# A change to a kernel

A Trainium2 kernel in Tile. Each change is traced through the code before it is run; then its result is given, and at the end why.

## The inputs

From the reference program:

~~~python
D_MODEL = 1024
BATCH = 1
SEQ = 1024
DEPTH = 1
DEC_BATCH = 8
DEC_SEQ = 1
PAST_LEN = 512
PAGE_SIZE = 128
HEAD_DIM = 64
N_HEADS_A = (D_MODEL // 2) // HEAD_DIM
D_A = N_HEADS_A * HEAD_DIM
D_B = D_MODEL // 4
D_C = D_MODEL // 4
D_MIX = D_A + D_B + D_C
D_IN = 3 * D_A + 2 * D_B + D_C
DILATED = ((128, 1), (512, 4), (2048, 16))
WINDOW_MAX = 2048
BLK = 128
CONV_WIDTH = 31
POOL_WINDOWS = (2, 4, 8, 16)
POOL_GROUP = D_C // len(POOL_WINDOWS)
POOL_PREFIX = max(POOL_WINDOWS) - 1
NUM_BUCKETS = 32
MAX_EXACT = NUM_BUCKETS // 2
REL_MAX_DIST = WINDOW_MAX
D_FF = ((8 * D_MODEL // 3 + 255) // 256) * 256
EPS = 1e-6
NEG_INF = -1e30
kernel_name = 'hybrid_dilated_conv_pool_decoder_step'
_drawn_inputs = setup_inputs
def setup_inputs(seed: int = 0) -> dict:
    key = jax.random.key(seed)
    ks = jax.random.split(key, 32)
    f32 = jnp.float32
    def nrm(k, shape, scale):
        return jax.random.normal(k, shape, f32) * scale
    w_buf = min(WINDOW_MAX, PAST_LEN)
    return {
        'x_prompt': nrm(ks[0], (BATCH, SEQ, D_MODEL), 1.0),
        'x_sample': nrm(ks[1], (DEC_BATCH, DEC_SEQ, D_MODEL), 1.0),
        'cache_attn_k': nrm(ks[2], (DEPTH, DEC_BATCH, w_buf, N_HEADS_A, HEAD_DIM), 1.0),
        'cache_attn_v': nrm(ks[3], (DEPTH, DEC_BATCH, w_buf, N_HEADS_A, HEAD_DIM), 1.0),
        'cache_conv': nrm(ks[4], (DEPTH, DEC_BATCH, CONV_WIDTH - 1, D_B), 0.5),
        'cache_pool': nrm(ks[5], (DEPTH, DEC_BATCH, POOL_PREFIX, D_C), 1.0),
        'rel_bias': nrm(ks[6], (NUM_BUCKETS, N_HEADS_A), 0.5),
        'g_ffn1': 1.0 + nrm(ks[7], (DEPTH, D_MODEL), 0.05),
        'w_ffn1_gu': nrm(ks[8], (DEPTH, D_MODEL, 2 * D_FF), D_MODEL ** -0.5),
        'w_ffn1_down': nrm(ks[9], (DEPTH, D_FF, D_MODEL), D_FF ** -0.5),
        'g_mix': 1.0 + nrm(ks[10], (DEPTH, D_MODEL), 0.05),
        'w_in': nrm(ks[11], (DEPTH, D_MODEL, D_IN), D_MODEL ** -0.5),
        'g_q': 1.0 + nrm(ks[12], (DEPTH, HEAD_DIM), 0.05),
        'g_k': 1.0 + nrm(ks[13], (DEPTH, HEAD_DIM), 0.05),
        'conv_w': nrm(ks[14], (DEPTH, CONV_WIDTH, D_B), CONV_WIDTH ** -0.5),
        'conv_b': nrm(ks[15], (DEPTH, D_B), 0.02),
        'conv_ln_g': 1.0 + nrm(ks[16], (DEPTH, D_B), 0.05),
        'conv_ln_b': nrm(ks[17], (DEPTH, D_B), 0.02),
        'conv_pw': nrm(ks[18], (DEPTH, D_B, D_B), D_B ** -0.5),
        'pool_w': nrm(ks[19], (DEPTH, len(POOL_WINDOWS), POOL_GROUP, POOL_GROUP), POOL_GROUP ** -0.5),
        'pool_scale': 1.0 + nrm(ks[20], (DEPTH, D_C), 0.1),
        'w_out': nrm(ks[21], (DEPTH, D_MIX, D_MODEL), D_MIX ** -0.5),
        'g_ffn2': 1.0 + nrm(ks[22], (DEPTH, D_MODEL), 0.05),
        'w_ffn2_gu': nrm(ks[23], (DEPTH, D_MODEL, 2 * D_FF), D_MODEL ** -0.5),
        'w_ffn2_down': nrm(ks[24], (DEPTH, D_FF, D_MODEL), D_FF ** -0.5),
    }
def setup_inputs(seed=0):
    import zlib
    import numpy as np
    out = dict(_drawn_inputs(seed))
    spreads = {}
    factors = {'g_q': 8.0, 'conv_b': 5.749, 'conv_ln_g': 3.266, 'conv_ln_b': 8.0, 'g_ffn2': 3.114}
    for name, (base, spread) in spreads.items():
        noise = np.random.default_rng([zlib.crc32(name.encode()), seed]).standard_normal(out[name].shape)
        drawn = base * np.exp(spread * noise) if base else spread * noise
        out[name] = __import__('jax').numpy.asarray(drawn.astype(out[name].dtype))
    for name, factor in factors.items():
        out[name] = (out[name] * factor).astype(out[name].dtype)
    return out
~~~

## The kernel

This version passes the check below. Parts that the changes do not touch are left out, as marked.

~~~python
import math
import numpy as np
import concourse.bass as bass
import concourse.tile as tile
from concourse import mybir
F32 = mybir.dt.float32
F32R = mybir.dt.float32r
AF = mybir.ActivationFunctionType
ALU = mybir.AluOpType
PSUM = bass.MemoryType.PSUM
DRAM = bass.MemoryType.DRAM
P = 128
D = 1024
KT = D // P
SEQ = 1024
NS = 8
T = SEQ + NS
CW = T // 3
CH = [slice(i * CW, (i + 1) * CW) for i in range(3)]
FF = 2816
NF = FF // P
PAST = 512
EPS = 1e-6
NEG = -1e30
NEAR = list(range(PAST - 128, PAST))
FAR = list(range(0, PAST - 128, 4))
# ... lines 27 to 32 stand in the diff
                  / np.float32(math.log(128)) * np.float32(16)).astype(np.int32)
    return np.where(d < 16, d, np.minimum(large, 31))
def _count(d):
    return ((d >= 0) & (d <= 128)) * 1 + ((d >= 0) & (d <= 512) & (d % 4 == 0)) + ((d >= 0) & (d % 16 == 0))
def _rows(d):
    d = np.asarray(d)
    m = np.zeros((33, d.size), np.float32)
    c = _count(d)
    ok = d >= 0
    m[_bucket(np.maximum(d, 0))[ok], np.arange(d.size)[ok]] = 1.0
    m[32] = np.where(c > 0, np.log(np.maximum(c, 1)), NEG).astype(np.float32)
    return m
def _constants():
    out = {}
    e = np.zeros((P, 3, P), np.float32)
    e[:, 0] = np.eye(P)
    e[:, 1] = 1.0 / D
# ... lines 50 to 71 stand in the diff
            w = WINDOWS[2 * t + q]
            pc[q * 64:(q + 1) * 64, t, 0] = 1.0 / w
            pc[q * 64:(q + 1) * 64, t, 1:] = w / np.minimum(w, np.arange(16) + 1.0)
    out["c_pool"] = pc
    return out
VEC = {}
def _layout(i):
    a = {k: np.asarray(v) for k, v in i.items()}
    o = _constants()
    x = np.concatenate([a["x_prompt"][0], a["x_sample"][:, 0]], axis=0).T
    o["x"] = x.reshape(KT, P, 3, CW).transpose(2, 1, 0, 3)
    for n in "12":
        w = a[f"w_ffn{n}_gu"][0].reshape(KT, P, 2, NF, P)
        o[f"wgu{n}"] = w.transpose(3, 2, 1, 0, 4).reshape(NF, 2, P, D)
        o[f"wdn{n}"] = a[f"w_ffn{n}_down"][0].reshape(NF, P, D)
    w = a["w_in"][0]
    o["win"] = w.reshape(KT, P, 18, P).transpose(2, 1, 0, 3).reshape(18, P, D)
    o["wv"] = w[:, 1024:1536].reshape(2, 4, P, 2, 256).transpose(3, 0, 2, 1, 4).reshape(2, 2, P, D)
    o["wout"] = a["w_out"][0].reshape(KT, P, 8, P).transpose(2, 1, 0, 3).reshape(8, P, D)
    pw = a["conv_pw"][0].reshape(2, P, 256).transpose(1, 0, 2).reshape(P, 512)
    pl = np.zeros((P, 2, P), np.float32)
    for g in range(4):
        q = g % 2
        pl[q * 64:(q + 1) * 64, g // 2, q * 64:(q + 1) * 64] = a["pool_w"][0, g]
    o["wsm"] = np.concatenate([pw, pl.reshape(P, 256)], axis=1)
    cols = []
    VEC.clear()
    def put(name, m):
        VEC[name] = sum(c.shape[1] for c in cols)
        cols.append(m)
    put("g1", a["g_ffn1"][0].reshape(KT, P).T)
    put("gm", a["g_mix"][0].reshape(KT, P).T)
    put("g2", a["g_ffn2"][0].reshape(KT, P).T)
    put("gq", np.tile(a["g_q"][0], 2)[:, None])
    put("gk", np.tile(a["g_k"][0], 2)[:, None])
    put("cw", a["conv_w"][0].reshape(31, 2, P).transpose(2, 1, 0).reshape(P, 62))
    put("cb", a["conv_b"][0].reshape(2, P).T)
    put("lg", a["conv_ln_g"][0].reshape(2, P).T)
    put("lb", a["conv_ln_b"][0].reshape(2, P).T)
# ... lines 111 to 118 stand in the diff
    cv = cv.reshape(8, PAST, 512)
    o["cv"] = cv[:, keys]
    o["cconv"] = a["cache_conv"][0].transpose(2, 0, 1).reshape(2, P, 8, 30)
    o["cpool"] = a["cache_pool"][0].transpose(2, 0, 1).reshape(2, P, 8, 15)
    return {k: np.ascontiguousarray(v) for k, v in o.items()}
OUTS = {
    "yT": (D, T), "kT": (512, T), "vN": (T, 512),
    "convp": (256, 30), "convs": (256, 8, 30), "poolp": (256, 15), "pools": (256, 8, 15),
}
class Trunk:
    def __init__(self, tc, io):
        self.tc, self.nc, self.io = tc, tc.nc, io
# ... lines 131 to 146 stand in the diff
        return self.psp.tile([P, 512], F32, tag="ps", name="ps")
    def s2(self):
        return self.s2p.tile([P, 1024], F32, tag="s2", name="s2")
    def hi(self, out, src):
        self.nc.scalar.activation(out, src, AF.Copy)
    def lo(self, out, src, hi, eng=None):
        (eng or self.nc.vector).tensor_tensor(out, src, hi.bitcast(F32), op=ALU.subtract)
    def unit(self, src, eng=None, n=D):
        nc = self.nc
        raw = self.wrp.tile([P, D], F32, tag="wr", name="wr")
        nc.sync.dma_start(raw[:, :n], src)
        hi = self.whp.tile([P, D], F32R, tag="wh", name="whi")
        lo = self.whp.tile([P, D], F32R, tag="wh", name="wlo")
        self.hi(hi[:, :n], raw[:, :n])
        self.lo(lo[:, :n], raw[:, :n], hi[:, :n], eng)
        return hi, lo
    def mm3(self, out, pairs):
        mm = self.nc.tensor.matmul
        n = len(pairs)
        for i, (wh, wl, xh, xl) in enumerate(pairs):
            mm(out, wh, xh, start=i == 0, stop=False)
            mm(out, wh, xl, start=False, stop=False)
            mm(out, wl, xh, start=False, stop=i == n - 1)
# ... lines 170 to 207 stand in the diff
        gu_w, dn_w, hm = {}, {}, {}
        def load_gu(f):
            if f < NF:
                gu_w[f] = [self.unit(wgu[f, s]) for s in range(2)]
        def gu(f):
            w = gu_w.pop(f)
            mh, ml = self.pg("mh", F32R), self.pg("ml", F32R)
            for c in range(3):
                pg, pu = self.ps(), self.ps()
# ... lines 217 to 224 stand in the diff
        def down(gi):
            fs = [2 * gi, 2 * gi + 1]
            order = [(d, c) for d in range(KT) for c in range(3)]
            if gi == G - 1:
                order = [(d, c) for c in range(3) for d in range(KT)]
            for d, c in order:
                ps = self.s2()[:, :CW]
                col = slice(d * P, (d + 1) * P)
# ... lines 233 to 238 stand in the diff
            gu(2 * gi)
            load_gu(2 * gi + 2)
            if gi:
                down(gi - 1)
# ... lines 243 to 248 stand in the diff
        self.h = h = [self.pg(f"h{k}") for k in range(KT)]
        self.mat = cst.tile([P, 3, P], F32, name="mat")
# ... lines 251 to 256 stand in the diff
        for c in range(3):
            for k in range(KT):
# ... lines 259 to 269 stand in the diff
        self.mix = self.mixer()
        h = [self.pg(f"h{k}") for k in range(KT)]
        for k in range(KT):
            nc.scalar.dma_start(h[k][:, :T], hd[k])
        mh, ml = self.mix
        for d in range(KT):
            hi, lo = self.unit(io["wout"][d])
            for c in range(3):
                ps = self.ps()[:, :CW]
                self.mm3(ps, [(hi[:, k * P:(k + 1) * P], lo[:, k * P:(k + 1) * P], mh[k][:, CH[c]], ml[k][:, CH[c]])
                              for k in range(KT)])
# ... lines 281 to 303 stand in the diff
        nc.scalar.dma_start(onehot2[0:33, 0:128], io["c_rel"][:, 1024:1152])
        rows = self.pg("rows")
        rows2 = self.t("rows2")
        for i in range(2):
            ps = self.ps()
            nc.tensor.matmul(ps[0:8, :], rel[:, 0:8], onehot[0:33, i * 512:(i + 1) * 512], start=True, stop=True)
            nc.vector.tensor_copy(rows[0:8, i * 512:(i + 1) * 512], ps[0:8, :])
        ps = self.ps()
        nc.tensor.matmul(ps[0:8, 0:128], rel[:, 0:8], onehot2[0:33, 0:128], start=True, stop=True)
        nc.vector.tensor_copy(rows2[0:8, 0:128], ps[0:8, 0:128])
        rd = self.dr.tile([8, 1152], F32, name="rd")
        nc.scalar.dma_start(rd[:, 0:1024], rows[0:8, 0:1024])
        nc.scalar.dma_start(rd[:, 1024:1152], rows2[0:8, 0:128])
        zd = []
        for i in range(8):
            z = self.dr.tile([P, 1168], F32, name=f"zd{i}")
            nc.scalar.dma_start(bass.AP(z.tensor, z.offset, [[1153, P], [1, 1151]]),
                                bass.AP(rd.tensor, rd.offset + i * 1152, [[0, P], [1, 1151]]))
# ... lines 322 to 331 stand in the diff
            x = self.pg(f"cx{t}")
            nc.gpsimd.memset(x[:, 0:16], 0.0)
            w = self.unit(win[16 + t], nc.gpsimd)
# ... lines 335 to 341 stand in the diff
            cx.append(x)
        for t in range(2):
            g = self.pg(f"glu{t}")
            nc.gpsimd.memset(g[:, 0:30], 0.0)
            wg = self.unit(win[14 + t], nc.gpsimd)
            wv = self.unit(win[12 + t], nc.gpsimd)
            for c in range(3):
                pg, pv = self.ps()[:, :CW], self.ps()[:, :CW]
# ... lines 350 to 356 stand in the diff
            nc.scalar.dma_start(io["convs"][t * P:(t + 1) * P], ext[t][0][:, :, 1:31])
# ... lines 358 to 365 stand in the diff
            x = self.pg(f"qk{t}")
# ... lines 367 to 375 stand in the diff
                next(conv, None)
                next(conv, None)
# ... lines 378 to 387 stand in the diff
            for i in range(9):
                tok = slice(i * P, (i + 1) * P) if i < 8 else slice(T - P, T)
                ps = self.ps()[:, 0:256]
                mm = nc.tensor.matmul
                for k in range(KT):
                    s = slice((k % 4) * 256, (k % 4 + 1) * 256)
                    wh, wl = ws[k // 4]
                    mm(ps, self.xh[k][:, tok], wh[:, s], start=k == 0, stop=False)
# ... lines 396 to 404 stand in the diff
        for i in range(8):
            nc.scalar.dma_start(io["vN"][i * P:(i + 1) * P], vt[i // 2][:, i % 2, :])
        nc.scalar.dma_start(io["vN"][SEQ:T], vs[120:128])
# ... lines 408 to 419 stand in the diff
        mh, ml = [], []
        self.attention(qk, vt, zd, smp, mh, ml)
        for x in late:
            xh, xl = self.pg("mixh", F32R), self.pg("mixl", F32R)
            for c in range(3):
                self.hi(xh[:, CH[c]], x[:, CH[c]])
                self.lo(xl[:, CH[c]], x[:, CH[c]], xh[:, CH[c]], nc.gpsimd)
            mh.append(xh)
            ml.append(xl)
        return mh, ml
    def pool_windows(self, t, x, pe, poolc):
        nc = self.nc
        g = nc.gpsimd
        n = 16 + SEQ
        s = [x]
        cur = x
        for w in (1, 2, 4, 8)[:2 + 2 * t]:
            nxt = self.pg("win")
            g.memset(nxt[:, 0:16], 0.0)
            g.tensor_tensor(nxt[:, 16:n], cur[:, 16:n], cur[:, 16 - w:n - w], op=ALU.add)
            s.append(nxt)
            cur = nxt
        out = self.pg("pooled")
        for q in range(2):
            w = WINDOWS[2 * t + q]
            src = s[2 * t + q + 1]
            sl = slice(q * 64, (q + 1) * 64)
            nc.vector.tensor_tensor(src[sl, 16:32], src[sl, 16:32], poolc[sl, t, 1:17], op=ALU.mult)
            nc.vector.scalar_tensor_tensor(out[sl, 0:SEQ], src[sl, 16:n], poolc[sl, t, 0:1], x[sl, 16:n],
                                           op0=ALU.mult, op1=ALU.subtract)
            red = self.t("red")
            nc.vector.tensor_reduce(red[sl, 0:8], pe[sl, :, 16 - w:16], op=ALU.add, axis=mybir.AxisListType.X)
            nc.vector.scalar_tensor_tensor(out[sl, SEQ:T], red[sl, 0:8], poolc[sl, t, 0:1], pe[sl, :, 15],
                                           op0=ALU.mult, op1=ALU.subtract)
        return out
    def conv_taps(self, glu, ext):
        nc = self.nc
        self.cy = []
        for t in range(2):
            y = self.pg(f"cy{t}")
            self.cy.append(y)
            prod = self.t("cprod")
            cw = VEC["cw"] + 31 * t
            pv = prod[:, 0:248].rearrange("p (b j) -> p b j", j=31)
            nc.gpsimd.tensor_tensor(pv, ext[t], self.vec[:, cw:cw + 31].unsqueeze(1).to_broadcast([P, 8, 31]),
                                    op=ALU.mult)
            red = self.t("cred")
            nc.vector.tensor_reduce(red[:, 0:8], pv, op=ALU.add, axis=mybir.AxisListType.X)
            nc.vector.tensor_scalar(y[:, SEQ:T], red[:, 0:8], self.v("cb", t), None, op0=ALU.add)
            for j in range(31):
                src = glu[t][:, j:j + SEQ]
                if j == 0:
                    nc.vector.tensor_scalar(y[:, 0:SEQ], src, self.v("cw", 31 * t), self.v("cb", t),
                                            op0=ALU.mult, op1=ALU.add)
                else:
                    nc.vector.scalar_tensor_tensor(y[:, 0:SEQ], src, self.v("cw", 31 * t + j), y[:, 0:SEQ],
                                                   op0=ALU.mult, op1=ALU.add)
                yield
    def conv_tail(self):
        nc, io = self.nc, self.io
        wsm = self.unit(io["wsm"][:, 0:512], nc.gpsimd, 512)
        y = self.cy
        z = [(self.pg("zh", F32R), self.pg("zl", F32R)) for _ in range(2)]
        for c in range(3):
            ps = self.ps()[:, :CW]
            for t in range(2):
                nc.tensor.matmul(ps, self.mat[:, 2, :], y[t][:, CH[c]], start=t == 0, stop=t == 1)
            sq = []
            for t in range(2):
                nc.vector.tensor_tensor(y[t][:, CH[c]], y[t][:, CH[c]], ps, op=ALU.subtract)
                s = self.t("sq")
                nc.scalar.activation(s, y[t][:, CH[c]], AF.Square)
                sq.append(s)
            ps = self.ps()[:, :CW]
            for t in range(2):
                nc.tensor.matmul(ps, self.mat[:, 2, :], sq[t], start=t == 0, stop=t == 1)
            sd, r = self.t("sd"), self.t("r")
            nc.scalar.activation(sd, ps, AF.Sqrt, bias=self.eps)
            nc.vector.reciprocal(r, sd)
            for t in range(2):
                yy = y[t][:, CH[c]]
                nc.vector.scalar_tensor_tensor(yy, yy, self.v("lg", t), r, op0=ALU.mult, op1=ALU.mult)
        for c in range(3):
            for t in range(2):
                yy = y[t][:, CH[c]]
                nc.scalar.activation(yy, yy, AF.Silu, bias=self.v("lb", t))
                self.hi(z[t][0][:, CH[c]], yy)
                self.lo(z[t][1][:, CH[c]], yy, z[t][0][:, CH[c]])
            for m in range(2):
                ps = self.ps()[:, :CW]
                self.mm3(ps, [(wsm[0][:, k * 256 + m * P:k * 256 + (m + 1) * P],
                               wsm[1][:, k * 256 + m * P:k * 256 + (m + 1) * P],
                               z[k][0][:, CH[c]], z[k][1][:, CH[c]]) for k in range(2)])
                nc.scalar.activation(y[m][:, CH[c]], ps, AF.Copy)
        return y
    def pool_tail(self, pooled):
        nc, io = self.nc, self.io
        w = self.unit(io["wsm"][:, 512:768], nc.gpsimd, 256)
        for t in range(2):
            dh, dl = self.pg("dh", F32R), self.pg("dl", F32R)
            self.hi(dh[:, 0:T], pooled[t][:, 0:T])
            self.lo(dl[:, 0:T], pooled[t][:, 0:T], dh[:, 0:T], nc.gpsimd)
            for c in range(3):
                ps = self.ps()[:, :CW]
                col = slice(t * P, (t + 1) * P)
                self.mm3(ps, [(w[0][:, col], w[1][:, col], dh[:, CH[c]], dl[:, CH[c]])])
# ... lines 526 to 588 stand in the diff
        ident = self.mat[:, 0, :]
        mm = nc.tensor.matmul
        pair = {}
        def prep(p):
            q, k = qk[p], qk[4 + p]
            qs = [self.pg("qs", F32R) for _ in range(2)]
            k2 = [self.pg("k2", F32R) for _ in range(2)]
            kl = self.pg("kl", F32R)
            for e in range(2):
                a = slice(e * 64, (e + 1) * 64)
                o = slice((1 - e) * 64, (2 - e) * 64)
                self.hi(qs[e][a, 0:SEQ], q[a, 0:SEQ])
                self.lo(qs[e][o, 0:SEQ], q[a, 0:SEQ], qs[e][a, 0:SEQ])
                self.hi(k2[e][a, 0:SEQ], k[a, 0:SEQ])
                self.hi(k2[e][o, 0:SEQ], k[a, 0:SEQ])
                self.lo(kl[a, 0:SEQ], k[a, 0:SEQ], k2[e][a, 0:SEQ])
            bt = []
            for e in range(2):
                b = self.whp.tile([P, D], F32, tag="wh", name="bias")
                z = zd[2 * p + e]
                nc.sync.dma_start(b, bass.AP(z.tensor, z.offset + 127, [[1152, P], [1, D]]))
                bt.append(b)
            pair[p] = (qs, k2, kl, bt)
        def scores(p, i):
            qs, k2, kl, bt = pair[p]
            n = (i + 1) * P
            qc = slice(i * P, (i + 1) * P)
            out = []
            for e in range(2):
                a = slice(e * 64, (e + 1) * 64)
                S = self.s2()
                nn = max(n, 256)
                cuts = [(0, nn)] if nn <= 512 else [(0, 512), (512, max(nn, 768))]
                for c0, c1 in cuts:
                    mm(S[:, c0:c1], qs[e][:, qc], k2[e][:, c0:c1], start=True, stop=False)
                    mm(S[:, c0:c1], qs[e][a, qc], kl[a, c0:c1], start=False, stop=True)
                out.append(S)
            res = []
            for e in range(2):
                pt = self.pg("p")
                st = self.small()
                nc.vector.tensor_tensor_reduce(pt[:, 0:n], out[e][:, 0:n], bt[e][:, 896 - i * P:1024], scale=-1.0,
                                               scalar=3e38, op0=ALU.add, op1=ALU.min, accum_out=st[:, 0:1])
                nc.scalar.activation(pt[:, 0:n], pt[:, 0:n], AF.Exp, bias=st[:, 0:1], scale=-1.0,
                                     accum_out=st[:, 1:2])
                nc.vector.reciprocal(st[:, 2:3], st[:, 1:2])
                dg = self.t("dg")
                nc.gpsimd.tensor_scalar(dg[:, 0:P], ident, st[:, 2:3], None, op0=ALU.mult)
                res.append((pt, dg))
            return res
        def values(p, i, res, O):
            n = i + 1
            pts = []
            for e in range(2):
                pt, dg = res[e]
                pT = self.pg("pT")
                for j0 in range(0, n, 4):
                    js = range(j0, min(n, j0 + 4))
                    ps = self.ps()
                    for j in js:
                        mm(ps[:, (j - j0) * P:(j - j0 + 1) * P], pt[:, j * P:(j + 1) * P], dg[:, 0:P],
                           start=True, stop=True)
# ... lines 651 to 653 left out
                    else:
                        nc.scalar.activation(pT[:, j0 * P:j0 * P + w], ps[:, 0:w], AF.Copy)
                pts.append(pT)
            qc = slice((i % 4) * P, (i % 4 + 1) * P)
            for j in range(n):
                for e in range(2):
                    a = slice(e * 64, (e + 1) * 64)
                    hc = (2 * p + e) * 64
                    mm(O[a, qc], vt[j // 2][:, j % 2, hc:hc + 64], pts[e][:, j * P:(j + 1) * P],
                       start=j == 0, stop=j == n - 1)
            if i == 3:
                mh.append(self.pg("mixh", F32R))
                ml.append(self.pg("mixl", F32R))
                self.hi(mh[p][:, SEQ:T], smp[:, p, :])
                self.lo(ml[p][:, SEQ:T], smp[:, p, :], mh[p][:, SEQ:T])
            if i % 4 == 3:
                col = slice((i - 3) * P, (i + 1) * P)
                self.hi(mh[p][:, col], O)
                self.lo(ml[p][:, col], O, mh[p][:, col])
# ... lines 673 to 675 left out
        O = None
        for n, (p, i) in enumerate(steps):
            nxt = None
            if i == 2 and p < 3:
                prep(p + 1)
            if n + 1 < len(steps):
                nxt = scores(*steps[n + 1])
            if i % 4 == 0:
                O = self.ps()
            values(p, i, res, O)
            res = nxt
    def small(self):
        return self.tmp.tile([P, 4], F32, tag="sm", name="sm")
def kernel(**inputs):
# ... lines 690 to 693 left out
    io = {n: nc.dram_tensor(n, a.shape, mybir.dt.from_np(a.dtype), kind="ExternalInput").ap()
          for n, a in arrays.items()}
    for n, s in OUTS.items():
        io[n] = nc.dram_tensor(n, s, F32, kind="ExternalOutput").ap()
# ... lines 698 to 700 left out
    y, k, v = r["yT"].T, r["kT"].T, r["vN"]
    heads = (8, 64)
    return tuple(np.ascontiguousarray(m) for m in (
        y[:SEQ].reshape(1, SEQ, D), y[SEQ:].reshape(NS, 1, D),
        k[:SEQ].reshape(1, 1, SEQ, *heads), v[:SEQ].reshape(1, 1, SEQ, *heads),
        r["convp"].T.reshape(1, 1, 30, 256), r["poolp"].T.reshape(1, 1, 15, 256),
        k[SEQ:].reshape(1, NS, 1, *heads), v[SEQ:].reshape(1, NS, 1, *heads),
        r["convs"].transpose(1, 2, 0)[None], r["pools"].transpose(1, 2, 0)[None]))
~~~

## The check

Each version is built for the chip and then run in the instruction-level simulator with its race detector on. The run must end, and the outputs must be finite and agree with the reference within bounds. A version can fail by a data race, a semaphore race, a deadlock, NaN or inf, wrong values, a read of memory that it has not written, or a refusal by the build. The simulator fills memory that was never written with NaN and refuses most reads of bytes that still belong to an earlier tile. Tile gives a tile its slot at its first write; tiles of one tag take their slots in the order in which the code first writes them, while other ready work may be reordered; a deadlock over slots is found when the kernel is built.

## Change 1, to the kernel above

~~~diff
--- before.py
+++ after.py
@@ -27,6 +27,7 @@
 NKEY = len(NEAR) + len(FAR) + 1
 WINDOWS = (2, 4, 8, 16)
 PG = 1064
+NPG, NWR, NWH, NTMP = 30, 2, 12, 9
 def _bucket(d):
     d = np.asarray(d)
     large = 16 + (np.log(np.maximum(d, 1).astype(np.float32) / np.float32(16))
@@ -50,22 +51,24 @@
     e[:, 2] = 1.0 / 256
     out["c_mat"] = e
     s = np.zeros((P, 8, 16), np.float32)
-    b = np.zeros((16, 8, P), np.float32)
+    b = np.zeros((48, 8, P), np.float32)
     for t in range(8):
         s[:64, t, 2 * t] = 1.0 / 64
         s[64:, t, 2 * t + 1] = 1.0 / 64
-        b[2 * t, t, :64] = 1.0
-        b[2 * t + 1, t, 64:] = 1.0
+        b[[2 * t, 32 + 2 * t], t, :64] = 1.0
+        b[[2 * t + 1, 33 + 2 * t], t, 64:] = 1.0
     out["c_sel"] = s
     out["c_bc"] = b
     out["c_rel"] = _rows(1023 - np.arange(1152))
     out["c_srel"] = _rows(PAST - np.array(NEAR + FAR + [PAST]))
-    hm = np.zeros((64, 512), np.float32)
-    fold = np.zeros((64, 8), np.float32)
-    for r in range(64):
-        hm[r, (r % 8) * 64:(r % 8 + 1) * 64] = 1.0
-        fold[r, r // 8] = 1.0
-    out["c_hm"] = np.concatenate([hm, fold], axis=1)
+    hm = np.zeros((P, 528), np.float32)
+    for r in range(P):
+        g, h = divmod(r, 32)
+        if h < 8:
+            hm[r, h * 64:(h + 1) * 64] = 1.0
+            hm[r, 512 + g] = 1.0
+            hm[r, 520 + 4 + g] = 1.0
+    out["c_hm"] = hm
     pc = np.zeros((P, 2, 17), np.float32)
     for t in range(2):
         for q in range(2):
@@ -111,8 +114,10 @@
     put("ps", a["pool_scale"][0].reshape(2, P).T)
     o["vec"] = np.concatenate(cols, axis=1)
     rb = a["rel_bias"]
-    o["rel"] = np.concatenate([np.concatenate([rb, np.ones((1, 8), np.float32)], axis=0),
-                               np.concatenate([np.tile(rb, (1, 8)), np.ones((1, 64), np.float32)], axis=0)], axis=1)
+    one = np.concatenate([rb, np.ones((1, 8), np.float32)], axis=0)
+    four = np.zeros((33, 4, 32), np.float32)
+    four[:, :, 0:8] = one[:, None]
+    o["rel"] = np.concatenate([one, four.reshape(33, P)], axis=1)
     ck, cv = a["cache_attn_k"][0], a["cache_attn_v"][0]
     keys = NEAR + FAR
     o["ckt"] = ck[:, keys].reshape(8, NKEY - 1, 4, P).transpose(2, 3, 0, 1)
@@ -131,16 +136,18 @@
     def run(self):
         tc = self.tc
         with tc.tile_pool(name="cst", bufs=1) as self.cst, \
-                tc.tile_pool(name="pgs", bufs=29) as self.pgs, \
-                tc.tile_pool(name="wr", bufs=2) as self.wrp, \
-                tc.tile_pool(name="wh", bufs=12) as self.whp, \
-                tc.tile_pool(name="tmp", bufs=8) as self.tmp, \
+                tc.tile_pool(name="pgs", bufs=NPG) as self.pgs, \
+                tc.tile_pool(name="wr", bufs=NWR) as self.wrp, \
+                tc.tile_pool(name="wh", bufs=NWH) as self.whp, \
+                tc.tile_pool(name="tmp", bufs=NTMP) as self.tmp, \
                 tc.tile_pool(name="dr", bufs=1, space=DRAM) as self.dr, \
                 tc.tile_pool(name="ps", bufs=4, space=PSUM) as self.psp, \
                 tc.tile_pool(name="s2", bufs=2, space=PSUM) as self.s2p:
             self.body()
     def pg(self, name, dt=F32):
         return self.pgs.tile([P, PG], dt, tag="pg", name=name)
+    def wpage(self, name, dt=F32):
+        return self.whp.tile([P, D], dt, tag="wh", name=name)
     def t(self, name, w=CW, dt=F32):
         return self.tmp.tile([P, w], dt, tag="t", name=name)
     def ps(self):
@@ -170,38 +177,36 @@
     def v(self, name, i=0):
         k = VEC[name] + i
         return self.vec[:, k:k + 1]
-    def norm(self, h, g, c):
+    def scaled(self, h, g, k, c):
         nc = self.nc
-        acc = None
-        for k in range(KT):
-            sq = self.t("sq")
-            nc.scalar.activation(sq, h[k][:, CH[c]], AF.Square)
-            if acc is None:
-                acc = sq
-            else:
-                nxt = self.t("sacc")
-                nc.vector.tensor_tensor(nxt, acc, sq, op=ALU.add)
-                acc = nxt
-        ps = self.ps()
-        nc.tensor.matmul(ps[:, :CW], self.mat[:, 1, :], acc, start=True, stop=True)
-        sd = self.t("sd")
-        nc.scalar.activation(sd, ps[:, :CW], AF.Sqrt, bias=self.eps)
-        r = self.t("r")
-        nc.vector.reciprocal(r, sd)
-        for k in range(KT):
-            xn = self.t("xn")
-            nc.vector.scalar_tensor_tensor(xn, h[k][:, CH[c]], self.v(g, k), r, op0=ALU.mult, op1=ALU.mult)
-            self.hi(self.xh[k][:, CH[c]], xn)
-            self.lo(self.xl[k][:, CH[c]], xn, self.xh[k][:, CH[c]])
+        src = h[k][:, CH[c]]
+        xh, xl = self.xh[k][:, CH[c]], self.xl[k][:, CH[c]]
+        nc.scalar.activation(xh, src, AF.Copy, scale=self.v(g, k))
+        nc.vector.scalar_tensor_tensor(xl, src, self.v(g, k), xh.bitcast(F32), op0=ALU.mult, op1=ALU.subtract)
+        sq = self.t("sq")
+        nc.scalar.activation(sq, src, AF.Square)
+        if k == 0:
+            self.acc[c] = sq
+        else:
+            nxt = self.t("sacc")
+            nc.gpsimd.tensor_tensor(nxt, self.acc[c], sq, op=ALU.add)
+            self.acc[c] = nxt
+        if k == KT - 1:
+            ps = self.ps()
+            nc.tensor.matmul(ps[:, :CW], self.mat[:, 1, :], self.acc[c], start=True, stop=True)
+            sd = self.t("sd")
+            nc.scalar.activation(sd, ps[:, :CW], AF.Sqrt, bias=self.eps)
+            nc.vector.reciprocal(self.r[:, CH[c]], sd)
     def new_x(self):
         self.xh = [self.pg("xh", F32R) for _ in range(KT)]
         self.xl = [self.pg("xl", F32R) for _ in range(KT)]
+        self.acc = [None] * 3
     def proj(self, w, c, out):
         hi, lo = w
         xh, xl = self.xh, self.xl
         self.mm3(out, [(hi[:, k * P:(k + 1) * P], lo[:, k * P:(k + 1) * P], xh[k][:, CH[c]], xl[k][:, CH[c]])
                        for k in range(KT)])
-    def ffn(self, h, n):
+    def ffn(self, h, n, done):
         nc = self.nc
         wgu, wdn = self.io[f"wgu{n}"], self.io[f"wdn{n}"]
         G = NF // 2
@@ -217,8 +222,11 @@
                 self.proj(w[0], c, pg[:, :CW])
                 self.proj(w[1], c, pu[:, :CW])
                 sg, m = self.t("sg"), self.t("m")
-                nc.scalar.activation(sg, pg[:, :CW], AF.Silu)
+                r = self.r[:, CH[c]]
+                nc.vector.tensor_tensor(sg, pg[:, :CW], r, op=ALU.mult)
+                nc.scalar.activation(sg, sg, AF.Silu)
                 nc.vector.tensor_tensor(m, pu[:, :CW], sg, op=ALU.mult)
+                nc.gpsimd.tensor_tensor(m, m, r, op=ALU.mult)
                 self.hi(mh[:, CH[c]], m)
                 self.lo(ml[:, CH[c]], m, mh[:, CH[c]])
             hm[f] = (mh, ml)
@@ -233,6 +241,8 @@
                 self.mm3(ps, [(dn_w[f][0][:, col], dn_w[f][1][:, col], hm[f][0][:, CH[c]], hm[f][1][:, CH[c]])
                               for f in fs])
                 nc.vector.scalar_tensor_tensor(h[d][:, CH[c]], ps, 0.5, h[d][:, CH[c]], op0=ALU.mult, op1=ALU.add)
+                if gi == G - 1:
+                    done(d, c)
         load_gu(0)
         for gi in range(G):
             load_gu(2 * gi + 1)
@@ -243,6 +253,8 @@
             for f in (2 * gi, 2 * gi + 1):
                 dn_w[f] = self.unit(wdn[f])
             gu(2 * gi + 1)
+        if n == 1:
+            self.new_x()
         down(G - 1)
     def body(self):
         nc, io, cst = self.nc, self.io, self.cst
@@ -251,6 +263,7 @@
         nv = io["vec"].shape[1]
         self.vec = cst.tile([P, nv], F32, name="vec")
         self.eps = cst.tile([P, 1], F32, name="eps")
+        self.r = cst.tile([P, T], F32, name="r")
         nc.vector.memset(self.eps, EPS)
         nc.scalar.dma_start(self.vec, io["vec"])
         nc.scalar.dma_start(self.mat, io["c_mat"])
@@ -259,11 +272,9 @@
                 nc.scalar.dma_start(h[k][:, CH[c]], io["x"][c, :, k])
         self.new_x()
         for c in range(3):
-            self.norm(h, "g1", c)
-        self.ffn(h, 1)
-        self.new_x()
-        for c in range(3):
-            self.norm(h, "gm", c)
+            for k in range(KT):
+                self.scaled(h, "g1", k, c)
+        self.ffn(h, 1, lambda d, c: self.scaled(h, "gm", d, c))
         hd = self.dr.tile([KT, P, T], F32, name="hd")
         for k in range(KT):
             nc.scalar.dma_start(hd[k], h[k][:, :T])
@@ -281,23 +292,35 @@
                 nc.vector.tensor_tensor(h[d][:, CH[c]], ps, h[d][:, CH[c]], op=ALU.add)
         self.new_x()
         for c in range(3):
-            self.norm(h, "g2", c)
-        self.ffn(h, 2)
-        for c in range(3):
-            for d in range(KT):
-                nc.sync.dma_start(io["yT"][d * P:(d + 1) * P, CH[c]], h[d][:, CH[c]])
+            for k in range(KT):
+                self.scaled(h, "g2", k, c)
+        self.ffn(h, 2, lambda d, c: nc.sync.dma_start(io["yT"][d * P:(d + 1) * P, CH[c]], h[d][:, CH[c]]))
     def mixer(self):
         nc, io, cst = self.nc, self.io, self.cst
         win = io["win"]
-        sel = cst.tile([P, 8, 16], F32, name="sel")
+        misc = cst.tile([P, 344], F32, name="misc")
+        at = [0]
+        def part(rows, *shape):
+            n = int(np.prod(shape))
+            v = misc[0:rows, at[0]:at[0] + n]
+            at[0] += n
+            if len(shape) == 2:
+                v = v.rearrange("p (a b) -> p a b", b=shape[1])
+            return v
+        sel = part(P, 8, 16)
         nc.scalar.dma_start(sel, io["c_sel"])
-        bc = cst.tile([16, 8, P], F32, name="bc")
-        nc.scalar.dma_start(bc, io["c_bc"])
-        ident = self.mat[:, 0, :]
-        poolc = cst.tile([P, 2, 17], F32, name="poolc")
+        poolc = part(P, 2, 17)
         nc.scalar.dma_start(poolc, io["c_pool"])
-        rel = cst.tile([33, 72], F32, name="rel")
+        rel = part(33, 136)
         nc.scalar.dma_start(rel, io["rel"])
+        gq = part(P, 1)
+        nc.vector.tensor_scalar(gq, self.v("gq"), 0.125, None, op0=ALU.mult)
+        smp = part(P, 4, 8)
+        vr = part(P, 9)
+        bcx = self.wpage("bcx", F32R)
+        bcr = self.wpage("bcr")
+        nc.scalar.dma_start(bcr[0:48, 0:D], io["c_bc"].rearrange("p a b -> p (a b)"))
+        nc.scalar.activation(bcx[0:48, 0:D], bcr[0:48, 0:D], AF.Copy)
         onehot = self.pg("onehot")
         nc.scalar.dma_start(onehot[0:33, 0:1024], io["c_rel"][:, 0:1024])
         onehot2 = self.t("onehot2")
@@ -322,10 +345,11 @@
             zd.append(z)
         glu, cx = [], []
         ext = []
+        extp = self.wpage("extp")
         for t in range(2):
-            e = cst.tile([P, 8, 31], F32, name=f"ext{t}")
+            e = extp[:, t * 248:(t + 1) * 248].rearrange("p (a b) -> p a b", b=31)
             nc.scalar.dma_start(e[:, :, 0:30], io["cconv"][t])
-            pe = cst.tile([P, 8, 16], F32, name=f"pext{t}")
+            pe = extp[:, 496 + t * 128:496 + (t + 1) * 128].rearrange("p (a b) -> p a b", b=16)
             nc.scalar.dma_start(pe[:, :, 0:15], io["cpool"][t])
             ext.append((e, pe))
         for t in range(2):
@@ -335,7 +359,7 @@
             for c in range(3):
                 ps = self.ps()[:, :CW]
                 self.proj(w, c, ps)
-                nc.scalar.activation(x[:, 16 + c * CW:16 + (c + 1) * CW], ps, AF.Copy)
+                nc.vector.tensor_tensor(x[:, 16 + c * CW:16 + (c + 1) * CW], ps, self.r[:, CH[c]], op=ALU.mult)
             nc.gpsimd.tensor_copy(ext[t][1][:, :, 15], x[:, 16 + SEQ:16 + T])
             nc.scalar.dma_start(io["poolp"][t * P:(t + 1) * P], x[:, 16 + SEQ - 15:16 + SEQ])
             nc.scalar.dma_start(io["pools"][t * P:(t + 1) * P], ext[t][1][:, :, 1:16])
@@ -350,7 +374,9 @@
                 self.proj(wg, c, pg)
                 self.proj(wv, c, pv)
                 sg = self.t("sg")
-                nc.scalar.activation(sg, pg, AF.Sigmoid)
+                nc.vector.tensor_tensor(sg, pg, self.r[:, CH[c]], op=ALU.mult)
+                nc.scalar.activation(sg, sg, AF.Sigmoid)
+                nc.gpsimd.tensor_tensor(sg, sg, self.r[:, CH[c]], op=ALU.mult)
                 nc.vector.tensor_tensor(g[:, 30 + c * CW:30 + (c + 1) * CW], pv, sg, op=ALU.mult)
             nc.gpsimd.tensor_copy(ext[t][0][:, :, 30], g[:, 30 + SEQ:30 + T])
             nc.scalar.dma_start(io["convp"][t * P:(t + 1) * P], g[:, SEQ:SEQ + 30])
@@ -358,8 +384,9 @@
             glu.append(g)
         pooled = [self.pool_windows(t, cx[t], ext[t][1], poolc) for t in range(2)]
         conv = self.conv_taps(glu, [e[0] for e in ext])
-        stat = cst.tile([16, T], F32, name="stat")
-        nc.vector.memset(stat, 0.0)
+        stp = self.pg("stat")
+        stat = stp[0:16, 0:T]
+        nc.gpsimd.memset(stat, 0.0)
         qk = []
         for t in range(8):
             w = self.unit(win[t], nc.gpsimd)
@@ -367,9 +394,9 @@
             for c in range(3):
                 ps = self.ps()[:, :CW]
                 self.proj(w, c, ps)
-                nc.scalar.activation(x[:, CH[c]], ps, AF.Copy)
+                nc.vector.tensor_tensor(x[:, CH[c]], ps, self.r[:, CH[c]], op=ALU.mult)
                 sq = self.t("sq")
-                nc.scalar.activation(sq, ps, AF.Square)
+                nc.scalar.activation(sq, x[:, CH[c]], AF.Square)
                 p2 = self.s2()[0:16, :CW]
                 nc.tensor.matmul(p2, sel[:, t, :], sq, start=True, stop=True)
                 nc.vector.tensor_tensor(stat[:, CH[c]], p2, stat[:, CH[c]], op=ALU.add)
@@ -378,10 +405,17 @@
             qk.append(x)
         nc.scalar.activation(stat, stat, AF.Sqrt, bias=self.eps[0:16])
         nc.vector.reciprocal(stat, stat)
-        gq = cst.tile([P, 1], F32, name="gq")
-        nc.vector.tensor_scalar(gq, self.v("gq"), 0.125, None, op0=ALU.mult)
+        rr = self.pg("rr", F32R)
+        nc.gpsimd.memset(rr.bitcast(F32), 0.0)
+        self.hi(rr[0:16, 0:T], stat)
+        self.lo(rr[32:48, 0:T], stat, rr[0:16, 0:T])
         vt = [self.whp.tile([P, 2, 512], F32, tag="wh", name=f"v{i}") for i in range(4)]
-        vs = cst.tile([P, 512], F32, name="vs")
+        vs = self.wpage("vs")[:, 0:512]
+        for i in range(9):
+            tok = slice(i * P, (i + 1) * P) if i < 8 else slice(T - P, T)
+            ps = self.ps()
+            nc.tensor.matmul(ps[:, 0:1], self.r[0:1, tok], self.mat[0:1, 0, 0:1], start=True, stop=True)
+            nc.scalar.activation(vr[:, i:i + 1], ps[:, 0:1], AF.Copy)
         for hf in range(2):
             col = slice(hf * 256, (hf + 1) * 256)
             ws = [self.unit(io["wv"][hf, kh], nc.gpsimd) for kh in range(2)]
@@ -396,9 +430,9 @@
                     mm(ps, self.xh[k][:, tok], wl[:, s], start=False, stop=False)
                     mm(ps, self.xl[k][:, tok], wh[:, s], start=False, stop=k == KT - 1)
                 if i < 8:
-                    nc.scalar.activation(vt[i // 2][:, i % 2, col], ps, AF.Copy)
+                    nc.scalar.activation(vt[i // 2][:, i % 2, col], ps, AF.Copy, scale=vr[:, i:i + 1])
                 else:
-                    nc.scalar.activation(vs[96:128, col], ps[96:128], AF.Copy)
+                    nc.scalar.activation(vs[96:128, col], ps[96:128], AF.Copy, scale=vr[96:128, i:i + 1])
                 next(conv, None)
         for _ in conv:
             pass
@@ -408,12 +442,11 @@
         for t in list(range(4, 8)) + list(range(4)):
             for c in range(3):
                 ps = self.ps()[:, :CW]
-                nc.tensor.matmul(ps, bc[:, t, :], stat[:, CH[c]], start=True, stop=True)
+                nc.tensor.matmul(ps, bcx[0:48, t * P:(t + 1) * P], rr[0:48, CH[c]], start=True, stop=True)
                 nc.vector.scalar_tensor_tensor(qk[t][:, CH[c]], qk[t][:, CH[c]], gq if t < 4 else self.v("gk"), ps,
                                                op0=ALU.mult, op1=ALU.mult)
             if t >= 4:
                 nc.scalar.dma_start(io["kT"][(t - 4) * P:(t - 3) * P], qk[t][:, 0:T])
-        smp = cst.tile([P, 4, 8], F32, name="smp")
         self.sample_attention(qk, vs, rel, smp)
         late = self.pool_tail(pooled) + self.conv_tail()
         late = late[2:] + late[:2]
@@ -526,63 +559,67 @@
                 nc.scalar.activation(pooled[t][:, CH[c]], ps, AF.Copy, scale=self.v("ps", t))
         return pooled
     def sample_attention(self, qk, vs, rel, smp):
-        nc, io, cst = self.nc, self.io, self.cst
-        hm = cst.tile([64, 520], F32, name="hm")
-        nc.scalar.dma_start(hm, io["c_hm"])
+        nc, io = self.nc, self.io
+        mm = nc.tensor.matmul
+        nf = NKEY - P
+        hm = self.pg("hm")
+        nc.scalar.dma_start(hm[:, 0:528], io["c_hm"])
         srel = self.t("srel")
         nc.scalar.dma_start(srel[0:33, 0:NKEY], io["c_srel"])
-        S = self.s2()[0:64, 0:NKEY]
-        nc.tensor.matmul(S, rel[:, 8:72], srel[0:33, 0:NKEY], start=True, stop=False)
+        S = self.s2().rearrange("p (r j) -> p r j", j=512)[:, :, 0:NKEY]
+        for r in range(2):
+            mm(S[:, r, :], rel[:, 8:136], srel[0:33, 0:NKEY], start=True, stop=False)
+        qs = self.pg("qs")
+        nc.gpsimd.memset(qs[:, 0:1024], 0.0)
         for p in range(4):
-            if p % 2 == 0:
-                qs = self.pg("qs")
-                nc.gpsimd.memset(qs[:, 0:1024], 0.0)
-            q0 = (p % 2) * 512
             for e in range(2):
                 sl = slice(e * 64, (e + 1) * 64)
-                nc.vector.tensor_copy(qs[sl, q0 + 2 * p + e:q0 + 2 * p + e + 505:72], qk[p][sl, SEQ:T])
-            for hf in range(2):
+                q0 = p * 256 + 2 * p + e
+                nc.vector.tensor_copy(qs[sl, q0:q0 + 225:32], qk[p][sl, SEQ:T])
+            for r in range(2):
                 kt = self.pg("kt")
                 kv = kt[:, 0:4 * NKEY].rearrange("p (b j) -> p b j", j=NKEY)
-                nc.sync.dma_start(kv[:, :, 0:NKEY - 1], io["ckt"][p, :, hf * 4:(hf + 1) * 4])
-                nc.vector.tensor_copy(kv[:, :, NKEY - 1], qk[4 + p][:, SEQ + hf * 4:SEQ + hf * 4 + 4])
-                for b4 in range(4):
-                    b = hf * 4 + b4
-                    nc.tensor.matmul(S, qs[:, q0 + b * 64:q0 + (b + 1) * 64], kv[:, b4, :], start=False,
-                                     stop=p == 3 and b == 7)
-        pr = self.t("pr")
+                nc.sync.dma_start(kv[:, :, 0:NKEY - 1], io["ckt"][p, :, r * 4:(r + 1) * 4])
+                nc.vector.tensor_copy(kv[:, :, NKEY - 1], qk[4 + p][:, SEQ + r * 4:SEQ + r * 4 + 4])
+                for g in range(4):
+                    q0 = p * 256 + (4 * r + g) * 32
+                    mm(S[32 * g:32 * g + 32, r, :], qs[:, q0:q0 + 32], kv[:, g, :], start=False, stop=p == 3)
+        pr = self.pg("pr")
         st = self.t("st")
-        nc.vector.tensor_scalar(pr[0:64, 0:NKEY], S, -1.0, None, op0=ALU.mult)
-        nc.vector.tensor_reduce(st[0:64, 0:1], pr[0:64, 0:NKEY], op=ALU.min, axis=mybir.AxisListType.X)
-        nc.scalar.activation(pr[0:64, 0:NKEY], pr[0:64, 0:NKEY], AF.Exp, bias=st[0:64, 0:1], scale=-1.0,
-                             accum_out=st[0:64, 1:2])
-        nc.vector.reciprocal(st[0:64, 2:3], st[0:64, 1:2])
-        dg = self.t("dg")
-        nc.vector.tensor_scalar(dg[0:64, 0:64], self.mat[0:64, 0, 0:64], st[0:64, 2:3], None, op0=ALU.mult)
-        ptm = []
-        for i, (k0, n) in enumerate(((0, 128), (128, NKEY - 128))):
-            ps = self.ps()[0:n, 0:64]
-            nc.tensor.matmul(ps, pr[0:64, k0:k0 + n], dg[0:64, 0:64], start=True, stop=True)
-            m = self.pg("ptm")
-            nc.gpsimd.memset(m[0:n, 0:576], 0.0)
-            nc.vector.tensor_copy(m[0:n, 0:576].rearrange("p (b x) -> p b x", x=72)[:, :, 0:8],
-                                  ps.rearrange("p (b h) -> p b h", h=8))
-            ptm.append(m)
-        O = self.s2()[0:64, 0:512]
-        nf = NKEY - 128
-        for b in range(8):
-            vb = self.pg("vb")
-            vv = vb[:, 0:1024].rearrange("p (i f) -> p i f", i=2)
-            nc.sync.dma_start(vv[:, 0, :], io["cv"][b, 0:128])
-            nc.sync.dma_start(vv[0:nf - 1, 1, :], io["cv"][b, 128:NKEY - 1])
-            nc.scalar.dma_start(vv[nf - 1:nf, 1, :], vs[120 + b:121 + b, :])
-            nc.tensor.matmul(O, ptm[0][:, b * 64:(b + 1) * 64], vv[:, 0, :], start=b == 0, stop=False)
-            nc.tensor.matmul(O, ptm[1][0:nf, b * 64:(b + 1) * 64], vv[0:nf, 1, :], start=False, stop=b == 7)
+        prv = pr[:, 0:2 * NKEY].rearrange("p (r j) -> p r j", j=NKEY)
+        nc.vector.tensor_scalar(prv, S, -1.0, None, op0=ALU.mult)
+        nc.vector.tensor_reduce(st[:, 0:2], prv, op=ALU.min, axis=mybir.AxisListType.X)
+        for r in range(2):
+            nc.scalar.activation(prv[:, r, :], prv[:, r, :], AF.Exp, bias=st[:, r:r + 1], scale=-1.0,
+                                 accum_out=st[:, 2 + r:3 + r])
+        nc.vector.reciprocal(st[:, 4:6], st[:, 2:4])
+        ptm = self.pg("ptm")
+        for r in range(2):
+            dg = self.t("dg")
+            nc.vector.tensor_scalar(dg[:, 0:P], self.mat[:, 0, :], st[:, 4 + r:5 + r], None, op0=ALU.mult)
+            for i, (k0, n) in enumerate(((0, P), (P, nf))):
+                ps = self.ps()[0:n, 0:P]
+                mm(ps, prv[:, r, k0:k0 + n], dg[:, 0:P], start=True, stop=True)
+                nc.vector.tensor_copy(ptm[0:n, (2 * r + i) * P:(2 * r + i + 1) * P], ps)
         om = self.pg("om")
-        nc.vector.tensor_tensor(om[0:64, 0:512], O, hm[:, 0:512], op=ALU.mult)
+        for r in range(2):
+            O = self.ps()
+            for g in range(4):
+                vb = self.pg("vb")
+                vv = vb[:, 0:1024].rearrange("p (i f) -> p i f", i=2)
+                b = 4 * r + g
+                nc.sync.dma_start(vv[:, 0, :], io["cv"][b, 0:P])
+                nc.sync.dma_start(vv[0:nf - 1, 1, :], io["cv"][b, P:NKEY - 1])
+                nc.scalar.dma_start(vv[nf - 1:nf, 1, :], vs[120 + b:121 + b, :])
+                for i, n in enumerate((P, nf)):
+                    c0 = (2 * r + i) * P + 32 * g
+                    mm(O[32 * g:32 * g + 32, :], ptm[0:n, c0:c0 + 32], vv[0:n, i, :], start=i == 0, stop=i == 1)
+            nc.vector.tensor_tensor(om[:, r * 512:(r + 1) * 512], O, hm[:, 0:512], op=ALU.mult)
         for p in range(4):
             ps = self.ps()[:, 0:8]
-            nc.tensor.matmul(ps, om[0:64, p * P:(p + 1) * P], hm[:, 512:520], start=True, stop=True)
+            for r in range(2):
+                mm(ps, om[:, r * 512 + p * P:r * 512 + (p + 1) * P], hm[:, 512 + 8 * r:520 + 8 * r],
+                   start=r == 0, stop=r == 1)
             nc.scalar.activation(smp[:, p, :], ps, AF.Copy)
     def attention(self, qk, vt, zd, smp, mh, ml):
         nc = self.nc
~~~

### Trace

1. Hunks in order.
 - Constants: `NPG, NWR, NWH, NTMP = 30, 2, 12, 9`.
 - `c_bc` grows to 48 rows, `c_hm` becomes [128, 528], and `rel` becomes [33, 136].
 - Pools: tag "pg" 29→30, "t" 8→9, "wr" and "wh" unchanged; `wpage` draws from "wh".
 - `norm` becomes `scaled`, which leaves x unnormalised and puts 1/rms in `self.r`.
 - `ffn` applies r after the projections, calls `done`, and runs `new_x` before the last `down` when n is 1.
 - Mixer: small constants move into `misc`; `bcx`, `bcr`, `extp` and `vs` go to "wh"; `stat` and `rr` go to "pg"; V is scaled by `vr`.
 - Head norms multiply `bcx` by `rr` in F32R.
 - `sample_attention` puts each sample on a 32-partition quadrant, in two rounds.

2. SBUF space. "pg" is 30·4256 = 127680, "wr" 8192, "wh" 49152, "t" 9·1376 = 12384, "sm" a few hundred bytes. Cst: mat 1536, vec 96·4 = 384, eps, r 4128, misc 1376. The total is about 205 thousand bytes. The Trainium skill's SBUF page gives about 208 KiB usable, 212992 bytes. More than 7 KiB remains.

3. Does `misc` hold its parts? 128 + 34 + 136 + 1 + 32 + 9 = 340 of 344. `rel` is `misc[0:33, ...]`, filled from a 33×136 array (8 + 4·32 columns). `extp` uses 2·248 + 2·128 = 752 of 1024. Column 30 of `e` and column 15 of `pe` are still written by the gpsimd copies. Every part has a writer before its reader.

4. Is the algebra of r right? `scaled` writes xh = round(h·g) and xl = h·g − xh; the square chain and the 1/D matrix give r, equal on all partitions. FFN: silu(pg·r)·pu·r. GLU: sigmoid(pg·r)·r·pv. q and k are multiplied by r before squaring, and cx gets r. V needs r per token on partitions: `self.r[0:1, tok]` as lhsT [1,128] against `mat[0:1,0,0:1]` = 1 gives a [128,1] column. For i = 8, tok is 904..1031, so `vr[96:128, 8]` matches `ps[96:128]`. All projections are covered.

5. `done` in the last `down`: order is c outer, d inner. `scaled(h,"gm",d,c)` follows the update of h[d][:, CH[c]]. At d = 0 the acc is sq, and at d = 7 r is written. Could the new r be seen by FFN1? gu(21) is written before `new_x` and `down(10)`, so its reads of r come earlier in the code and Tile orders the rewrite after them. Could the 16 new pages block? Live are h 8 and hm 4; the old xh/xl 16 leave after gu(21), which needs none of the new ones. No cycle. The chain keeps about three "t" slots out of nine.

6. "pg" in FFN: 8 + 16 + 4 from the previous pair + 2 for gu(2gi) = 30. It fits exactly.

7. "pg" in the mixer. Does the page for `stat` overfill? The two `next(conv, None)` lines are indented inside the c loop, so six calls run per t. The 32nd falls in t = 5, so cy1 follows qk5. By then 16 x pages, glu 2, pooled 2, cy0, six qk and stat make 28; cy1 makes 29; qk6 makes 30. qk7 needs glu0 back, whose last read is tap 31 of t = 0, already written in the code. It fits.

8. Then `rr`: at that point 16 + glu1 + pooled 2 + cy 2 + qk 8 + stat = 30, so `rr` would be page 31. Does something free a page without needing rr? 48 of 62 conv steps come before rr; the other 14 are called in the V loop. They read glu1 and write cy1, which already has its slot. They do not depend on rr. The V projections likewise need only "wh" slots and release xh/xl. rr is read first in the head-norm loop, after all of these. As other ready work may be reordered past the waiting memset, glu1 or an x page is freed and rr gets its slot. There is a stall here, but no dependency cycle.

9. "wh": bcx, extp, ws 4, vt 4, vs give 11 of 12. bcr ends after the Copy. The second half's ws waits for the first half's V matmuls, whose outputs go to vt and vs, already granted. bcx leaves after the head norms, vs after the sample DMAs. Bias pages take 2 or 4 beside vt's 4. No cycle.

10. Head norm: K = 48. rr rows 0:16 hold hi, 32:48 lo, 16:32 zero from the gpsimd memset; bcx rows 16:32 are zero from the host. So no unwritten row is read. Row 2t and row 32+2t both spread to partitions 0..63. `lo` reads stat and rr, both at partition 0, one quadrant. The memset goes through `rr.bitcast(F32)` while the matmul reads F32R; zero is exact there, though whether a builder check wants every writer to be F32R is not shown. The rows carrying values are written as F32R.

11. Sample scores: NKEY = 225. The bias matmul starts each bank over all 128 partitions with start=True. Then `S[32*g:32*g+32, r, :]` accumulates, M = 32 at column tile 32g. The PSUM page says bits are per quadrant × column, and all were set by the bias matmul, so these add. No second start clears them. qs: head 2p+e of sample b sits at p·256 + 32b + 2p+e; the last index is 999, within the memset 0:1024. Read at p·256 + (4r+g)·32: correct for b = 4r+g.

12. Padding rows h ≥ 8: rel is 0 and qs is 0, so scores are 0, exp is 1 and the sum is 225. Finite. Reduce [128,2,225] gives `st[:, 0:2]`; sums go to 2:4, reciprocals to 4:6.

13. Values: ptm column block (2r+i)·128 + 32g; n = 128 and 97, both written. vv row 96 comes from vs[120+b], rows 0..95 from 96 cached keys. `start=i == 0` on O[32g..] clears only that quadrant, so quadrants do not disturb each other. The column tiles share one bank but are not different row tiles, as K is 128 or 97. om masks by head; fold columns 512+g and 524+g place round r in columns 4r+g. All eight are right.

14. Names: the mixer's removed `ident` has no printed user there; `attention` defines its own. `smp`, `gq` and `poolc` keep their names.

15. Weighing: no fault was found. The riskiest access is rr, both as page 31 and as a mixed-dtype F32R operand. `next(conv, None)` in the V loop closes the first, and the zeroing memset closes the unwritten rows. The dtype check of the builder is the remaining doubt. Forecast: it passes.

Verdict before the run: it passes the check (chance of passing: 77 in 100).

### Result

The version passed the check.

## Why change 1 passed

A near version deadlocked:

~~~text
DeadlockException: Deadlock detected!
Tile qk7_8236 (needed by I-8262, InstTensorTensor from kernel.py::395) is waiting for a slot of tag 'pg' of pool 'pgs' (bufs=30); all of that tag's slots are held by bcx_6849, cy0_7514, cy1_8051, misc_6844, pooled_7440, pooled_7463, qk0_7482, qk1_7594, qk2_7700, qk3_7806, qk4_7912, qk5_8018, qk6_8130, stat_7474, xh_6474, xh_6475, xh_6476, xh_6477, xh_6478, xh_6479, xh_6480, xh_6481, xl_6482, xl_6483, xl_6484, xl_6485, xl_6486, xl_6487, xl_6488, xl_6489.
[cut]
~~~

From that version to this one:

~~~diff
--- before.py
+++ after.py
@@ -147,4 +147,6 @@
     def pg(self, name, dt=F32):
         return self.pgs.tile([P, PG], dt, tag="pg", name=name)
+    def wpage(self, name, dt=F32):
+        return self.whp.tile([P, D], dt, tag="wh", name=name)
     def t(self, name, w=CW, dt=F32):
         return self.tmp.tile([P, w], dt, tag="t", name=name)
@@ -297,5 +299,5 @@
         nc, io, cst = self.nc, self.io, self.cst
         win = io["win"]
-        misc = self.pg("misc")
+        misc = cst.tile([P, 344], F32, name="misc")
         at = [0]
         def part(rows, *shape):
@@ -316,6 +318,6 @@
         smp = part(P, 4, 8)
         vr = part(P, 9)
-        bcx = self.pg("bcx", F32R)
-        bcr = self.pg("bcr")
+        bcx = self.wpage("bcx", F32R)
+        bcr = self.wpage("bcr")
         nc.scalar.dma_start(bcr[0:48, 0:D], io["c_bc"].rearrange("p a b -> p (a b)"))
         nc.scalar.activation(bcx[0:48, 0:D], bcr[0:48, 0:D], AF.Copy)
@@ -344,5 +346,5 @@
         glu, cx = [], []
         ext = []
-        extp = self.pg("extp")
+        extp = self.wpage("extp")
         for t in range(2):
             e = extp[:, t * 248:(t + 1) * 248].rearrange("p (a b) -> p a b", b=31)
@@ -409,5 +411,5 @@
         self.lo(rr[32:48, 0:T], stat, rr[0:16, 0:T])
         vt = [self.whp.tile([P, 2, 512], F32, tag="wh", name=f"v{i}") for i in range(4)]
-        vs = self.pg("vs")[:, 0:512]
+        vs = self.wpage("vs")[:, 0:512]
         for i in range(9):
             tok = slice(i * P, (i + 1) * P) if i < 8 else slice(T - P, T)
@@ -565,5 +567,5 @@
         srel = self.t("srel")
         nc.scalar.dma_start(srel[0:33, 0:NKEY], io["c_srel"])
-        S = self.s2()[:, 0:2 * NKEY].rearrange("p (r j) -> p r j", j=NKEY)
+        S = self.s2().rearrange("p (r j) -> p r j", j=512)[:, :, 0:NKEY]
         for r in range(2):
             mm(S[:, r, :], rel[:, 8:136], srel[0:33, 0:NKEY], start=True, stop=False)
~~~

The deciding place is tag "pg" during the q/k loop. With qk0 to qk6 written, 16 xh/xl pages, 2 pooled, cy0, cy1, 7 qk and `stat` make 28 of 30 slots. Any glu page still being read adds to that.

In the near version `misc = self.pg("misc")` and `bcx = self.pg("bcx", F32R)` made it 30, and the message lists exactly those 30 while qk7, which I-8262 needs, waits for a slot. Neither page can leave: `bcx` is read by the head norms, which need every q/k page, and `misc` carries `smp`, read in `attention`. xh/xl wait for the V projections. There `vs = self.pg("vs")[:, 0:512]` is first written after qk7 in the same tag, so the ninth V block cannot drain its PSUM tile. Likely the "ps" slots then fill and the second half never runs; the message does not print that part.

The passing lines `misc = cst.tile([P, 344], F32, name="misc")` and `bcx = self.wpage("bcx", F32R)` leave room for qk7. With `vs` in "wh", V also drains without a "pg" slot, so a wait by `rr` can end. The rule, tiles of one tag taking slots in first-write order, comes from the section on the check; the full tag comes from the message.

On a chip. No chip run of this version is shown, and a pass in the simulator leaves that open.

The trace in hindsight. The forecast was right. Steps 7 and 8 decided it: 28, then cy1 as 29, qk6 as 30, and qk7 taking glu0's slot. Step 8 then has V freeing pages without `rr`, because vt and vs are not in "pg". Step 8 slips in two details that do not change its result: `self.lo(rr[32:48, 0:T], stat, rr[0:16, 0:T])` already reads `rr` before the head-norm loop, and the V projections need "wr" and "ps" slots as well as "wh" ones.

The near message lists no glu page although taps were still to be written in the code. So later-written taps did run ahead there, which supports step 8's reordering. Whether `rr` waited at all in the passing run is not shown.

The pass settles for the checker step 10's and 15's doubt about the memset through `rr.bitcast(F32)`. Step 14 rested on left-out lines, which it limited to printed users.

To carry over. When small constants move into a full rotating tag, count its live tiles at the peak and ask whether each can be released without the tile that waits. Check also that the work which frees the other slots does not need a later tile of that same tag.
